# Transformer block: gated delta-rule recurrence, windowed attention and feed-forward

A Trainium2 kernel in Tile, and a series of changes to it. Each change is traced through the code, then its result is given.

The kernel normalises and modulates 640 tokens, then runs a two-direction delta-rule recurrence, attention, gating and a feed-forward stage, with FP32 operands split into high and low F32R parts for many of the matmuls. The recurrence is driven by Python generators: five `prep` generators build triangular inverses on Vector, Scalar and PE, `step` generators carry the state, and `dense` supplies projection units that write v_d, qk_d, gt_d, g_d and mod2. Each `slot` call resumes the generators it is given, then pending finishing work, then one dense unit. Inside that region PE keeps the order in which the code issues its instructions, while the other engines take ready work by priority. Tiles come from tagged pools, and a new tile of a tag whose slots are all held waits until one of them is released.

## The inputs

The reference program's inputs, by name, type and shape:

~~~text
x_prompt: float32 [1, 128, 1024]
x_sample: float32 [1, 512, 1024]
c: float32 [1, 1024]
cache_na_k: float32 [1, 1, 8, 128, 64]
cache_na_v: float32 [1, 1, 8, 128, 64]
state_delta: float32 [1, 1, 2, 8, 64, 64]
c_ctx: float32 [1024]
w_ada: float32 [1, 1024, 6144]
b_ada: float32 [1, 6144]
norm_pre1: float32 [1, 1024]
norm_post1: float32 [1, 1024]
norm_pre2: float32 [1, 1024]
norm_post2: float32 [1, 1024]
w_in: float32 [1, 1024, 5664]
conv_w: float32 [1, 5, 1536]
a_log: float32 [1, 2, 8]
dt_bias: float32 [1, 2, 8]
dn_norm: float32 [1, 64]
na_rpb: float32 [1, 8, 15, 31]
w_ao: float32 [1, 512, 1024]
w_do: float32 [1, 512, 1024]
w_out: float32 [1, 1024, 1024]
w_ff1: float32 [1, 1024, 4096]
w_ff2: float32 [1, 4096, 1024]
~~~

## The kernel

This version passes the check below. Parts that the changes do not touch are left out, as marked.

~~~python
from contextlib import ExitStack
import numpy as np
import concourse.bass as bass
import concourse.tile as tile
from concourse import mybir
from concourse._compat import with_exitstack
F32 = mybir.dt.float32
F32R = mybir.dt.float32r
BF16 = mybir.dt.bfloat16
I32 = mybir.dt.int32
AF = mybir.ActivationFunctionType
ALU = mybir.AluOpType
AX = mybir.AxisListType
PSUM = bass.MemoryType.PSUM
P = 128
D = 1024
KT = 8
T = 640
HP = 4
EPS = 1e-6
NEG = -1e30
TILES = [(0, 128), (128, 128), (256, 128), (384, 128), (512, 128)]
HALVES = [(0, 320), (320, 320)]
FILL = ("qv", "vqmqmqmqmqmqmqmgmgagagagagagagaggagggggg")
PAIRS = [(0, 0), (1, 4), (2, 3), (3, 2), (4, 1)]
_CW = {}
def _const_arrays():
    p = np.arange(128)
    loc = p % 64
    same = (p[:, None] // 64) == (p[None, :] // 64)
    f64 = np.arange(64)
    packs = [
        [
            ("ident", np.eye(128)),
            ("mv_le", loc[:, None] <= f64[None, :]),
            ("mv_lt", loc[:, None] < f64[None, :]),
            ("mv_ge", loc[:, None] >= f64[None, :]),
            ("neg_up", NEG * (loc[:, None] > f64[None, :])),
            ("neg_lo", NEG * (loc[:, None] < f64[None, :])),
            ("blk", (loc[:, None] // 16) == np.arange(4)[None, :]),
            ("blk2", ((p[:, None] % 32) // 16) == np.arange(2)[None, :]),
            ("s16", (p[:, None] % 16) < np.arange(16)[None, :]),
            ("i16", (p[:, None] % 16) == np.arange(16)[None, :]),
            ("sel", (p[:, None] % 32) == np.arange(2)[None, :]),
        ],
        [
            ("m_gt", same & (p[:, None] > p[None, :])),
            ("m_ge", same & (p[:, None] >= p[None, :])),
            ("m_lt", same & (p[:, None] < p[None, :])),
            ("m_le", same & (p[:, None] <= p[None, :])),
            ("sel32", (p[:, None] % 32) == np.arange(32)[None, :]),
            ("h0", np.repeat(p[:, None] < 64, 128, 1)),
            ("h1", np.repeat(p[:, None] >= 64, 128, 1)),
        ],
    ]
    res = []
    for i, parts in enumerate(packs):
        off = 0
        out = []
        for n, a in parts:
            a = np.asarray(a, np.float32)
            _CW[n] = (i, off, a.shape[1])
            off += a.shape[1]
            out.append(a)
        res.append(np.ascontiguousarray(np.concatenate(out, 1)))
    return res
_CONST = _const_arrays()
def _rope_tables():
    nf = 16
    inv = np.float32(10000.0) ** (-np.arange(nf, dtype=np.float32) / np.float32(nf))
    pos = np.arange(512)
    cos = np.zeros((64, 512), np.float32)
    sin = np.zeros((64, 512), np.float32)
    for half, pp in ((0, pos // 64), (1, pos % 64)):
        ang = pp.astype(np.float32)[None, :] * inv.astype(np.float32)[:, None]
        c, s = np.cos(ang), np.sin(ang)
        cos[half * 32 : half * 32 + 16] = c
        cos[half * 32 + 16 : half * 32 + 32] = c
        sin[half * 32 : half * 32 + 16] = -s
        sin[half * 32 + 16 : half * 32 + 32] = s
    return np.concatenate([np.tile(cos, (2, 1)), np.tile(sin, (2, 1))], 1).astype(np.float32)
@with_exitstack
def body(ctx: ExitStack, tc: tile.TileContext, I, O, dbg=None):
    nc = tc.nc
    dbg = dbg or {}
    V, S, G, PE = nc.vector, nc.scalar, nc.gpsimd, nc.tensor
    def dump(name, ap):
        if name in dbg:
            nc.sync.dma_start(dbg[name], ap)
    cpool = ctx.enter_context(tc.tile_pool(name="cpool", bufs=1))
    wpool = ctx.enter_context(tc.tile_pool(name="wpool", bufs=4))
    pp = ctx.enter_context(tc.tile_pool(name="pp", bufs=2, space=PSUM))
    def ps_mm():
        return pp.tile([P, 512], F32, tag="mm", name="ps_mm", bufs=2)
    def ps_tp():
        return pp.tile([P, 512], F32, tag="tp", name="ps_tp", bufs=2)
    def ps_tb():
        return pp.tile([P, 512], F32, tag="tb", name="ps_tb", bufs=1)
    tcnt = [0]
    def ps_t3():
        tcnt[0] += 1
        return ps_tp() if tcnt[0] % 3 else ps_tb()
    def ps_st(i):
        return pp.tile([P, 512], F32, tag=f"st{i}", name=f"ps_st{i}", bufs=1)
    cst = [cpool.tile([P, _CONST[0].shape[1]], F32, tag="cst", name="cst"), None]
    nc.scalar.dma_start(cst[0], I["consts0"])
    def C(n):
        i, o, w = _CW[n]
        return cst[i][:, o : o + w]
    ident = C("ident")
    def newton_rsqrt(pool, x, n, tag, post=1.0):
        y = pool.tile([P, n], F32, tag=tag + "y", name=tag + "y")
        t = pool.tile([P, n], F32, tag=tag + "t", name=tag + "t")
        i = pool.tile([P, n], I32, tag=tag + "i", name=tag + "i")
# ... lines 115 to 126 left out
    def load_raw(src, pool=None, tag="raw"):
        pool = pool or (rawp if tag == "raw" else (wpool, 4))
        raw = pool[0].tile([P, 1024], F32, tag=tag, name="raw", bufs=pool[1])
        with tc.issue_after(behind[0]) if behind else ExitStack():
            lastd[0] = nc.sync.dma_start(raw, src).ins
        return raw
    def split(raw, kt, n, pool=None, eng=V):
        pool = pool or wpool
        hi = pool.tile([P, 1024], F32R, tag="whi", name="whi")
        lo = pool.tile([P, 1024], F32R, tag="wlo", name="wlo")
        S.copy(hi, raw)
        eng.tensor_tensor(lo, raw, hi.bitcast(F32), op=ALU.subtract)
        return [x.rearrange("p (k n) -> p k n", k=kt) for x in (hi, lo)]
    def load_w(src, kt, n, pool=None, eng=V):
        return split(load_raw(src), kt, n, pool, eng)
    def load_tok(src, n, pool=None):
        kt = 1024 // n
        res = []
        for i in range(src.shape[-1] // 1024):
            hi, lo = load_w(src[:, i * 1024 : i * 1024 + 1024], kt, n, pool)
            res += [(hi[:, j], lo[:, j]) for j in range(kt)]
        return res
    def mm3(out, pairs):
        n = len(pairs)
        for i, (ah, al, bh, bl) in enumerate(pairs):
            PE.matmul(out, ah, bh, start=(i == 0), stop=False)
            PE.matmul(out, ah, bl, start=False, stop=False)
            PE.matmul(out, al, bh, start=False, stop=(i == n - 1))
    csl = cpool.tile([P, KT, 32], F32, tag="csl", name="csl")
    b_ada = cpool.tile([P, 48], F32, tag="b_ada", name="b_ada")
    npre = cpool.tile([P, 16], F32, tag="npre", name="npre")
    mod1 = cpool.tile([P, 2, 8, 2], F32, tag="mod1", name="mod1")
    mod2 = cpool.tile([P, 2, 8, 2], F32, tag="mod2", name="mod2")
    g_d = tc.dram_tile([2, 2, D], F32, name="g_d")
    with tc.tile_pool(name="small0", bufs=1) as sp0:
        c2 = sp0.tile([P, 16], F32, tag="c2", name="c2")
# ... lines 163 to 165 left out
        th0 = sp0.tile([P, 16], F32, tag="th0", name="th0")
# ... lines 167 to 170 left out
    def ada_rows(c, pool):
        raws = [load_raw(I["w_ada"][c, :, i * 1024 : i * 1024 + 1024], tag=t).rearrange("p (k n) -> p k n", k=4)
                for i, t in enumerate(("whi", "wlo") if pool is gp else ("raw", "raw"))]
        ps = ps_mm()
        for k in range(KT):
            g = k % 4
            PE.matmul(ps[32 * g : 32 * g + 32, :256], csl[:, k, :], raws[k // 4][:, g, :],
                      start=(k < 4), stop=(k >= 4), tile_position=(0, 32 * g))
        rows = pool.tile([P, 256], F32, tag="gth", name="adarow", bufs=3)
        S.copy(rows, ps[:, :256])
        return rows
    def ada_cols(rows, kk, dst, bcol, nsel, pool):
        pc = ps_mm()
        for i in range(2):
            PE.matmul(pc[:, 2 * i : 2 * i + 2], rows[:, i * 128 : i * 128 + 128], C("sel"), start=True, stop=True)
        V.tensor_scalar(dst[:, 0, kk], pc[:, 0:2], b_ada[:, bcol + kk : bcol + kk + 1], None, op0=ALU.add)
        t = pool.tile([P, 2], F32, tag="adat", name="adat", bufs=2)
        V.tensor_scalar(t, pc[:, 2:4], b_ada[:, bcol + 8 + kk : bcol + 9 + kk], 1.0, op0=ALU.add, op1=ALU.add)
        V.tensor_scalar(dst[:, 1, kk], t, npre[:, nsel * 8 + kk : nsel * 8 + kk + 1], None, op0=ALU.mult)
    def ada_gate(rows, which, j, pool):
        pc = ps_mm()
        PE.matmul(pc[:2, :256], C("sel"), rows, start=True, stop=True)
        gb, gn = [pool.tile([2, 256], F32, tag="gth", name="gbn", bufs=3) for i in range(2)]
        for i, x in enumerate((gb, gn)):
            nc.sync.dma_start(x, I["gate_c"][which, j, i])
        V.tensor_tensor(gb, gb, pc[:2, :256], op=ALU.add)
        V.tensor_tensor(gb, gb, gn, op=ALU.mult)
        nc.sync.dma_start(g_d[which, :, j * 256 : j * 256 + 256], gb)
    def gate_bcast(which, pool):
        gB = pool.tile([P, 2, D], F32, tag="gB", name="gB", bufs=1)
        for r in range(2):
            nc.scalar.dma_start(gB[:, r], g_d[which, r : r + 1, :].to_broadcast([P, D]))
        return gB
    hctx = ExitStack()
    hpool = hctx.enter_context(tc.tile_pool(name="hpool", bufs=1))
    hhi = hpool.tile([P, KT, T], F32R, tag="hhi", name="hhi")
    hlo = hpool.tile([P, KT, T], F32R, tag="hlo", name="hlo")
    gctx = ExitStack()
    gp = gctx.enter_context(tc.tile_pool(name="gp", bufs=3, side="right", reuse_waits="tile"))
    rctx = ExitStack()
    tk = rctx.enter_context(tc.tile_pool(name="tk", bufs=1))
    ba = tk.tile([P, 5, 32], F32, tag="ba", name="ba")
    kqS = tk.tile([P, 2, HP, 644], F32, tag="kqS", name="kqS")
    kt = tk.tile([P, 5, 512], F32, tag="kt", name="kt")
    vt = tk.tile([P, 5, 512], F32, tag="vt", name="vt")
    beta = tk.tile([P, 5, 16], F32, tag="beta", name="beta")
    ghi = tk.tile([P, 5, 16], F32R, tag="ghi", name="ghi")
    glo = tk.tile([P, 5, 16], F32R, tag="glo", name="glo")
    E4 = tk.tile([P, 4, 5, 8], F32, tag="E4", name="E4")
    bp = tk.tile([P, 5, 16], F32, tag="bp", name="bp")
    EgS = tk.tile([P, 10, 2, 4], F32, tag="EgS", name="EgS")
    SX = tk.tile([P, 10, 6, 8], F32, tag="SX", name="SX")
    rq2 = tk.tile([P, 10, 8], F32, tag="rq2", name="rq2")
# ... lines 224 to 227 left out
    cv = cvx.enter_context(tc.tile_pool(name="cv", bufs=1, side="right", reuse_waits="tile"))
    rawp[:] = [cv, 4]
    cst[1] = cv.tile([P, _CONST[1].shape[1]], F32, tag="cst1", name="cst1")
    dnw = cv.tile([P, 512], F32, tag="dnw", name="dnw")
    ab = cv.tile([P, 64], F32, tag="ab", name="ab")
    cw = cv.tile([P, 60], F32, tag="cw", name="cw")
    with tc.tile_pool(name="xp", bufs=1, side="right") as xp:
# ... lines 235 to 239 left out
        with tc.manual_schedule(engines={mybir.EngineType.SP}):
# ... lines 241 to 243 left out
            ss = xp.tile([P, 5, 2], F32, tag="ss", name="ss")
            for a, b in ((0, 2), (2, 4), (4, 5)):
                for t in range(a, b):
                    for i in range(2):
                        sq = xp.tile([P, 512], F32, tag="xsq", name="xsq", bufs=2)
                        S.activation(sq, xh[i][:, t], AF.Square, accum_out=ss[:, t, i : i + 1])
                ms = xp.tile([P, 2], F32, tag="ms", name="ms", bufs=2)[:, : b - a]
# ... lines 251 to 262 left out
            AHEAD = 2
            for kk in range(KT + AHEAD):
# ... lines 265 to 274 left out
                hf = xp.tile([P, T], F32, tag="sq", name="hf", bufs=3)
# ... lines 276 to 293 left out
    def tok_pairs(t, w):
        a, n = TILES[t]
        return [(hhi[:, k, a : a + n], hlo[:, k, a : a + n], *w[k]) for k in range(KT)]
    def feat_pairs(whi, wlo, half):
        a, w = HALVES[half]
        return [(whi[:, k], wlo[:, k], hhi[:, k, a : a + w], hlo[:, k, a : a + w]) for k in range(KT)]
    TS = [0] + [132 + 128 * t for t in range(4)]
    rawp[:] = [cv, 4]
    behind.append(lastd[0])
    for t in range(5):
        ps = zps[t]
        zz = cv.tile([P, 512], F32, tag="zz", name="zz", bufs=2)
        zt = cv.tile([P, 512], F32, tag="zt", name="zt", bufs=2)
# ... lines 307 to 310 left out
    wba = cv.tile([P, KT, 32], F32, tag="wba", name="wba")
    with tc.issue_after(lastd[0]):
        nc.sync.dma_start(wba, I["w_ba"])
    baT = cv.tile([P, T], F32, tag="baT", name="baT")
# ... lines 315 to 330 left out
    t1 = cv.tile([P, 5, 16], F32, tag="t1", name="t1")
    t2 = cv.tile([P, 5, 16], F32, tag="t2", name="t2")
    t3 = cv.tile([P, 5, 16], F32, tag="t3", name="t3")
# ... lines 334 to 344 left out
    po = cv.tile([P, 5, 16], F32, tag="po", name="po")
# ... lines 346 to 351 left out
    gg = cv.tile([P, 5, 16], F32, tag="gg", name="gg")
# ... lines 353 to 357 left out
    mskr = tk.tile([P, 3, 128], F32R, tag="mskr", name="mskr")
    MR = {}
# ... lines 360 to 378 left out
    cb = cbx.enter_context(tc.tile_pool(name="cb", bufs=1, side="right", reuse_waits="tile"))
    SF, SB = [cb.tile([P, 5, 6, 8], F32, tag=n, name=n) for n in ("SF", "SB")]
# ... lines 381 to 383 left out
    cvb = [cb.tile([P, 648], F32, tag=f"cvb{i}", name=f"cvb{i}") for i in range(2)]
# ... lines 385 to 388 left out
    ss = cb.tile([P, 5, 8], F32, tag="ss", name="ss")
    vT = cb.tile([P, HP, 644], F32, tag="vT", name="vT")
    o, _ = _CW["h0"][1:]
    halves2 = cst[1][:, o + 127 : o + 129]
    for x in range(3):
        sT = (kqS[:, 1], kqS[:, 0], vT)[x]
        pss = ps_tb() if x == 0 else None
        for hp in range(HP):
# ... lines 397 to 405 left out
            y = cb.tile([P, 644], F32, tag="y", name="y", bufs=2)
# ... lines 407 to 410 left out
            ty = cb.tile([P, 644], F32, tag="ty", name="ty", bufs=1)
            S.activation(ty, y, AF.Tanh, scale=0.5)
            V.scalar_tensor_tensor(sT[:, hp], ty, 1.0, y, op0=ALU.add, op1=ALU.mult)
            if x == 0:
                s2 = cb.tile([P, 644], F32, tag="s2", name="s2", bufs=2)
# ... lines 416 to 418 left out
        for t in range(5) if x else ():
# ... lines 420 to 424 left out
            else:
                S.copy(kt[:, t], ps)
                s2 = cb.tile([P, 644], F32, tag="s2", name="s2", bufs=2)[:, :512]
                S.activation(s2, ps, AF.Square)
                V.tensor_reduce(ss[:, t], s2.rearrange("p (h d) -> p h d", h=8), axis=AX.X, op=ALU.add)
        if x < 2:
            s4 = cb.tile([P, 40], F32, tag="s4", name="s4")
# ... lines 432 to 461 left out
    dp = dpx.enter_context(tc.tile_pool(name="dp", bufs=1, side="right", reuse_waits="tile"))
    dn = dctx.enter_context(tc.tile_pool(name="dn", bufs=1, reuse_waits="tile"))
    rawp[:] = [gp, 2]
    idb = dn.tile([P, 128], BF16, tag="idb", name="idb")
    V.tensor_copy(idb, ident)
    negb = dn.tile([P, 2, 64], BF16, tag="negb", name="negb")
    V.tensor_copy(negb[:, 0], C("neg_up"))
    V.tensor_copy(negb[:, 1], C("neg_lo"))
    YZb = [[dn.tile([P, 512], F32, tag=f"YZ{d}{i}", name=f"YZ{d}{i}") for i in range(2)] for d in range(2)]
# ... lines 471 to 473 left out
    def bch(ap):
        return ap.unsqueeze(2).to_broadcast([P, 8, 64])
    def bcm(name):
        return C(name).unsqueeze(1).to_broadcast([P, 8, 64])
    def h8(ap):
        return ap.rearrange("p (h d) -> p h d", h=8)
    def tmp(name):
        return dp.tile([P, 512], F32, tag="tmp", name=name, bufs=2)
    def transpose4(src, out, ps=None):
        ps = ps_tp() if ps is None else ps
        for hp in range(HP):
            PE.transpose(ps[:, hp * 128 : hp * 128 + 128], src[:, hp * 128 : hp * 128 + 128], ident)
        S.copy(out.rearrange("p a b -> p (a b)"), ps)
    def decay(m, d, mv, stat, lower):
        ps = ps_tb() if (m, d) == (0, 1) else ps_tp()
        for i, g in enumerate((ghi, glo)):
            W = dp.tile([P, 512], F32R, tag="W", name="W", bufs=2)
            G.tensor_tensor(h8(W), bcm(mv), bch(g.bitcast(F32)[:, m, d * 8 : d * 8 + 8]), op=ALU.mult)
            PE.matmul(ps, MR[stat], W, start=(i == 0), stop=False)
        PE.matmul(h8(ps), idb, negb[:, lower].unsqueeze(1).to_broadcast([P, 8, 64]), start=False, stop=True)
        Dm = tmp("Dm")
        S.activation(Dm, ps, AF.Exp)
        return Dm
    def hq_view(ap):
        return ap.rearrange("p (a q d) -> p q a d", a=4, q=2)
    HS = [slice(0, 64), slice(64, 128)]
    def grams(m):
        res = [ps_tp().rearrange("p (i a d) -> p i a d", i=2, a=4) for hq in range(2)]
        for hp in range(HP):
            for par in range(2):
                a = TS[m] + 64 * par
                for hq, hs in enumerate(HS):
                    PE.matmul(res[hq][HS[par], :, hp], kqS[hs, 0, hp, a : a + 64], kqS[hs, :, hp, a : a + 64], start=True, stop=True)
        return res
    QD = [slice(32 * i, 32 * i + 32) for i in range(4)]
    seen = set()
    gr_d = tc.dram_tile([4, P, 1024], F32, name="gr_d")
    def prep(mf, mb, buf):
        U = dp.tile([P, 2, 512], F32, tag="U", name="U", bufs=2)
        KQD = []
        gr = None
        for d, m in ((0, mf), (1, mb)):
            known = m in seen
            if not known:
                seen.add(m)
            Dm = decay(m, d, "mv_le" if d == 0 else "mv_lt", "m_gt" if d == 0 else "m_ge", 0)
            DB = tmp("DB")
            G.tensor_tensor(h8(DB), h8(Dm), bch(bp[:, m, d * 8 : d * 8 + 8]), op=ALU.mult)
            if d == 1:
                yield
                Dm = decay(m, 1, "mv_ge", "m_lt", 1)
            if gr is None or mf != mb:
                gst = dp.tile([P, 2, 2, 4, 64], F32, tag="gst", name="gst")
                if known:
                    nc.scalar.dma_start(gst.rearrange("p q i a d -> p (q i a d)"), gr_d[m - 1])
                    gr = [gst[:, hq] for hq in range(2)]
                else:
                    gr = grams(m)
                    if mf != mb:
                        for hq in range(2):
                            S.copy(gst[:, hq], gr[hq])
                        nc.scalar.dma_start(gr_d[m - 1], gst.rearrange("p q i a d -> p (q i a d)"))
            for hq in range(2):
                V.tensor_tensor(hq_view(U[:, d])[:, hq], gr[hq][:, 0], hq_view(DB)[:, hq], op=ALU.mult)
            kq = dn.tile([P, 512], F32, tag="KQD", name=f"KQD{d}", bufs=4)
            for hq in range(2):
                V.tensor_tensor(hq_view(kq)[:, hq], gr[hq][:, 1], hq_view(Dm)[:, hq], op=ALU.mult)
            KQD.append(kq)
            if d == 0:
                yield
        U5 = U.rearrange("p d (h b c) -> p b (d h) c", h=8, b=4)
        Ud = dp.tile([P, 16, 16], F32, tag="Ud", name="Ud")
        V.tensor_scalar(Ud, U5[:, 0], C("blk")[:, 0:1], None, op0=ALU.mult)
        for b in range(1, 4):
            V.scalar_tensor_tensor(Ud, U5[:, b], C("blk")[:, b : b + 1], Ud, op0=ALU.mult, op1=ALU.add)
        V.tensor_tensor(Ud, Ud, C("s16").unsqueeze(1).to_broadcast([P, 16, 16]), op=ALU.mult)
        Y = dp.tile([P, 16, 16], F32, tag="Yd", name="Yd")
        V.tensor_copy(Y, C("i16").unsqueeze(2).to_broadcast([P, 16, 16]))
        for q in range(15, 0, -1):
            w = 16 - q
            tq = dp.tile([P, 16, 16], F32, tag="tq", name="tq")
            V.stream_shuffle(tq[:, q:, :].rearrange("p c u -> p (c u)"), Y[:, q:, :].rearrange("p c u -> p (c u)"),
                             [q] * 16 + [16 + q] * 16)
            V.tensor_tensor(tq[:, q:, :], tq[:, q:, :], Ud[:, :, q].unsqueeze(1).to_broadcast([P, w, 16]), op=ALU.mult)
            V.tensor_tensor(Y[:, q:, :], Y[:, q:, :], tq[:, q:, :], op=ALU.subtract)
        Yp = dp.tile([P, 16, 32], F32, tag="Yp", name="Yp", bufs=2)
        Yx = Y.rearrange("p c u -> p u c")
        for b in range(2):
            V.tensor_scalar(Yp[:, :, 16 * b : 16 * b + 16], Yx, C("blk2")[:, b : b + 1], None, op0=ALU.mult)
        Zp = dp.tile([P, 16, 32], F32, tag="Zp", name="Zp", bufs=2)
        flat = lambda t: t.rearrange("p u c -> p (u c)")
        V.transpose(flat(Zp), flat(Yp))
        yield
        pg_ = ps_tb()
        for u in range(16):
            d, h = u // 8, u % 8
            for qd in range(4):
                c0 = h * 64 + 32 * (qd % 2)
                PE.matmul(pg_[QD[qd], u * 32 : u * 32 + 32], U[32 * qd : 32 * qd + 16, d, c0 : c0 + 32],
                          Zp[32 * qd : 32 * qd + 16, u], start=True, stop=True, tile_position=(32 * qd, 32 * qd))
        Gm = dp.tile([P, 16, 32], F32, tag="Gm", name="Gm")
        S.copy(flat(Gm), pg_)
        yield
        pc_ = ps_tb()
        for u in range(16):
            for qd in range(4):
                PE.matmul(pc_[QD[qd], u * 32 : u * 32 + 32], Gm[QD[qd], u], Yp[QD[qd], u], start=True, stop=True,
                          tile_position=(32 * qd, 32 * qd))
        V.tensor_tensor(Yp[:, :, 16:32], Yp[:, :, 16:32], pc_.rearrange("p (u c) -> p u c", u=16)[:, :, 16:32], op=ALU.subtract)
        Zp = dp.tile([P, 16, 32], F32, tag="Zp", name="Zp", bufs=2)
        V.transpose(flat(Zp), flat(Yp))
        yield
        pg2 = ps_tb()
        for u in range(16):
            d, h = u // 8, u % 8
            for par in range(2):
                r1, r2 = QD[2 * par], QD[2 * par + 1]
                PE.matmul(pg2[r2, u * 32 : u * 32 + 32], U[r1, d, h * 64 + 32 : h * 64 + 64], Zp[r1, u], start=True, stop=True,
                          tile_position=(64 * par, 64 * par + 32))
        Gm = dp.tile([P, 16, 32], F32, tag="Gm", name="Gm")
        for par in range(2):
            r2 = QD[2 * par + 1]
            S.copy(flat(Gm)[r2], pg2[r2])
        yield
        pc2 = ps_tb()
        for h in range(8):
            for par in range(2):
                r1, r2 = QD[2 * par], QD[2 * par + 1]
                PE.matmul(pc2[r1, h * 32 : h * 32 + 32], Gm[r2, h], Yp[r2, h], start=True, stop=True,
                          tile_position=(64 * par + 32, 64 * par))
                PE.matmul(pc2[r2, h * 32 : h * 32 + 32], Yp[r2, 8 + h], Gm[r2, 8 + h], start=True, stop=True,
                          tile_position=(64 * par + 32, 64 * par + 32))
        YZ = [YZb[d][buf] for d in range(2)]
        for qd in range(4):
            c0 = 32 * (qd % 2)
            V.tensor_copy(h8(YZ[0])[QD[qd], :, c0 : c0 + 32], Yp[QD[qd], 0:8])
            S.copy(h8(YZ[1])[QD[qd], :, c0 : c0 + 32], Zp[QD[qd], 8:16])
        for par in range(2):
            r1, r2 = QD[2 * par], QD[2 * par + 1]
            S.activation(h8(YZ[0])[r1, :, 32:64], pc2[r1, :256].rearrange("p (h c) -> p h c", h=8), AF.Copy, scale=-1.0)
            S.activation(h8(YZ[1])[r2, :, 0:32], pc2[r2, :256].rearrange("p (h c) -> p h c", h=8), AF.Copy, scale=-1.0)
        prs.append(dict(YZ=YZ, KQD=KQD, m=(mf, mb)))
    def halves(si, m):
        a = si % 2
        return [(slice(64 * a, 64 * a + 64), m[0]), (slice(64 - 64 * a, 128 - 64 * a), m[1])]
    def rhs(si, m):
        r = dn.tile([P, 512], F32, tag="r", name="r", bufs=2)
        for d, (sl, mm) in enumerate(halves(si, m)):
            G.tensor_tensor(h8(r)[sl], h8(vt[:, mm])[sl], bch(SX[:, si, 4])[sl], op=ALU.mult)
        return r
    def step(si, pr, r, st, first, last=False):
        m = pr["m"]
        St = st[0]
        hv = halves(si, m)
        ts = [h[0] for h in hv]
        fx = [SX[:, si, i] for i in range(6)]
        def bhq(f, hq):
            return f[:, hq::2].unsqueeze(2).to_broadcast([P, 4, 64])
        if St is not None:
            ps = [ps_st(2 * hq).rearrange("p (i a d) -> p i a d", i=2, a=4) for hq in range(2)]
            for i in range(2):
                for hp in range(HP):
                    for d in range(2):
                        a = TS[m[d]] + ts[d].start
                        for hq, hs in enumerate(HS):
                            PE.matmul(ps[hq][ts[d], i, hp], kqS[hs, i, hp, a : a + 64], St[hs, d, hp], start=True, stop=True)
            kS = dn.tile([P, 512], F32, tag="kS", name="kS", bufs=1)
# ... lines 641 to 649 left out
        if not last:
            vd = dn.tile([P, 512], F32, tag="vd", name="vd", bufs=1)
            V.tensor_tensor(h8(vd), h8(pv), bch(fx[1]), op=ALU.mult)
        vn = dn.tile([P, 512], F32, tag="vn", name="vn", bufs=1)
        V.tensor_tensor(h8(vn), h8(pv), bch(fx[0]), op=ALU.mult)
        if St is not None:
            qS = dn.tile([P, 512], F32, tag="qS", name="qS", bufs=1)
            for hq in range(2):
                V.tensor_tensor(hq_view(qS)[:, hq], ps[hq][:, 1], bhq(fx[3], hq), op=ALU.mult)
        if not last:
            Sn = dn.tile([P, 2, HP, 64], F32, tag="S", name="S", bufs=2)
# ... lines 661 to 663 left out
        ot = dn.tile([P, 512], F32, tag="ot", name="ot", bufs=2)
# ... lines 665 to 699 left out
    def finish_o(ot, hv, rq, rq2):
        fz = dn.tile([P, 512], F32, tag="fz", name="fz")
        S.activation(fz, ot, AF.Square)
        s8 = dn.tile([P, 8], F32, tag="fs8", name="fs8", bufs=2)
# ... lines 704 to 708 left out
        zt = dn.tile([P, 512], F32, tag="fzt", name="fzt")
# ... lines 710 to 716 left out
        oT = dn.tile([P, HP, 128], F32, tag="fzt", name="oT")
# ... lines 718 to 721 left out
    def fill_v(c):
        w = load_tok(I["w_v"][c], 256)
        cs = slice(c * 256, c * 256 + 256)
        for t in range(5):
            ps = ps_mm()
            mm3(ps[:, :256], tok_pairs(t, w))
            vv = gp.tile([P, 320], F32, tag="gth", name="vv")
            S.copy(vv[:, :256], ps[:, :256])
            nc.sync.dma_start(v_d[t, :, cs], vv[:, :256])
            if t == 0:
                nc.sync.dma_start(O["vc"][:, cs], vv[:, :256])
            yield
    def fill_qk(i):
        hp, mi = i // 2, i % 2
        whi, wlo = load_w(I["w_qk"][i], KT, 128)
        for half in range(2):
            ps = ps_mm()
            mm3(ps[:, :320], feat_pairs(whi, wlo, half))
            vv = gp.tile([P, 320], F32, tag="gth", name="qk")
            S.activation(vv, ps[:, :320], AF.Copy, scale=(-0.125 if mi == 0 else 1.0))
            nc.sync.dma_start(qk_d[hp, mi, :, half * 320 : half * 320 + 320], vv)
            if mi == 1 and half == 0:
                nc.sync.dma_start(O["kc"][hp], vv[:, 0:128])
            yield
    def fill_gate(j):
        whi, wlo = load_w(I["w_gate"][j], KT, 128)
        for half in range(2):
            th = gp.tile([P, 320], F32, tag="gth", name="gth")
            ps = ps_mm()
            mm3(ps[:, :320], feat_pairs(whi, wlo, half))
            S.activation(th, ps[:, :320], AF.Tanh, scale=0.5)
            nc.sync.dma_start(gt_d[j, :, half * 320 : half * 320 + 320], th)
            yield
    def fill_mod(i):
        rows = ada_rows(8 + i, gp)
        yield lambda: ada_cols(rows, i, mod2, 24, 1, gp)
    def fill_ada(i):
        rows = ada_rows(16 + i, gp)
        yield lambda: ada_gate(rows, i // 4, i % 4, gp)
    def dense(kinds):
        cnt = cnts
        fns = dict(v=fill_v, q=fill_qk, g=fill_gate, m=fill_mod, a=fill_ada)
        late = None
        for ch in kinds:
            i = cnt[ch]
            cnt[ch] += 1
            for new in fns[ch](i):
                if late:
                    late()
                late = new
                yield
        if late:
            late()
    cnts = dict.fromkeys("vqgma", 0)
    prs, fin = [], []
    def ahead(offset, *gens):
        with tc.high_priority(offset=offset):
            for g in gens:
                next(g, None)
    for _ in dense(FILL[0]):
        pass
    with tc.manual_schedule(engines={mybir.EngineType.PE}):
        units = dense(FILL[1])
        fins = []
        def slot(*parts):
            for off, g in parts:
                ahead(off, g)
            fins.extend(fin)
            fin.clear()
            for f in fins:
                ahead(3000, f)
            ahead(4000, units)
        preps = [prep(*PAIRS[n], n % 2) for n in range(5)]
        for n in (0, 1):
            for _ in range(3):
                slot((3000, preps[n]))
        for _ in range(4):
            slot()
        for _ in range(4):
            slot((3000, preps[0]))
        st = [None]
        r = rhs(0, PAIRS[0])
        for n in range(5):
            P1, P2 = [preps[i] if i < 5 else iter(()) for i in (n + 1, n + 2)]
            for a in range(2):
                si = 2 * n + a
                s_ = step(si, prs[n], r, st, (a == 0) if n == 0 else n <= 2, si == 9)
                for i in range(0 if st[0] is not None else 1, 3):
                    slot((5000, s_))
                    if i == 1 and si < 9:
                        with tc.high_priority(offset=4500):
                            r = rhs(si + 1, PAIRS[(si + 1) // 2])
                    if n == 4 and i == 2:
                        slot()
            if n == 0:
                so, si_ = [x.rearrange("(e k) (a q v) -> q k e a v", e=2, q=2, v=64) for x in (O["st"], I["state"])]
                for d in range(2):
                    for hq, hs in enumerate(HS):
                        nc.scalar.dma_start(so[hq, :, d], st[0][hs, d])
                st[0] = dn.tile([P, 2, HP, 64], F32, tag="S", name="S0", bufs=2)
                for d in range(2):
                    for hq, hs in enumerate(HS):
                        nc.scalar.dma_start(st[0][hs, d], si_[hq, :, d])
            if n < 3:
                slot((3000, P2))
            if n < 4:
                for i in range(4):
                    slot((3000, P1), *([(3000, P2)] if i < 2 else []))
            if n == 3:
                dpx.close()
        for _ in range(3):
            slot()
    for _ in units:
        pass
    dump("od", od_d)
    behind.clear()
    dctx.close()
    rctx.close()
    lctx = ExitStack()
    mctx = ExitStack()
    mb = mctx.enter_context(tc.tile_pool(name="mb", bufs=1, reuse_waits="tile"))
    brh = [None, mb.tile([P, HP, T], F32R, tag="aoh", name="aoh")][::-1]
    brl = [None, mb.tile([P, HP, T], F32R, tag="aol", name="aol")][::-1]
    dop = mb.tile([P, KT, T], F32, tag="dop", name="dop")
    mg = mctx.enter_context(tc.tile_pool(name="mg", bufs=1, reuse_waits="tile"))
    mcx = ExitStack()
    mc = mcx.enter_context(tc.tile_pool(name="mc", bufs=1, reuse_waits="tile"))
    with (
        tc.tile_pool(name="at0", bufs=2, side="right", reuse_waits="tile") as at0,
        tc.tile_pool(name="at", bufs=2, side="right", reuse_waits="tile") as at,
    ):
        def load_vw(hp):
            vw = at.tile([P, 4, 2, 256], F32, tag="vw", name="vw", bufs=1)
            for b in range(4):
                for kt in range(2):
                    nc.scalar.dma_start(vw[:, b, kt], v_rc[4 * kt : 4 * kt + 4, W0[b] : W0[b] + 32, hp * 128 : hp * 128 + 256])
            return vw
# ... lines 859 to 861 left out
        rope = at0.tile([P, 1024], F32, tag="rope", name="rope", bufs=1)
        nc.scalar.dma_start(rope, I["rope"])
        ckT = at0.tile([P, HP, 128], F32, tag="ckT", name="ckT", bufs=1)
        nc.scalar.dma_start(ckT, I["ckT"])
        cvt = at0.tile([P, 512], F32, tag="cvt", name="cvt", bufs=1)
        nc.scalar.dma_start(cvt, I["cv"])
        vctx = at0.tile([P, 512], F32, tag="vctx", name="vctx", bufs=1)
        nc.scalar.dma_start(vctx, v_d[0])
        bias = [at0.tile([P, 384], F32, tag=f"bias{i}", name=f"bias{i}", bufs=1) for i in range(4)]
# ... lines 871 to 874 left out
        for hp in range(HP):
# ... lines 876 to 878 left out
            for mi in range(2):
                x = at0.tile([P, T], F32, tag=f"qk{mi}", name=f"qk{mi}", bufs=(1, 2)[mi])
                nc.scalar.dma_start(x, qk_d[hp, mi])
                xs = at0.tile([P, 512], F32, tag="xs", name="xs", bufs=1)
                V.stream_shuffle(xs, x[:, 128:640], swap)
                V.tensor_tensor(xs, xs, rope[:, 512:1024], op=ALU.mult)
                if mi == 0:
                    qb = at0.tile([P, T], F32, tag="qb", name="qb")
# ... lines 887 to 896 left out
            for b in range(5):
# ... lines 898 to 912 left out
                for hq, ps in enumerate(sps):
                    h = 2 * hp + hq
                    st = at.tile([P, 8], F32, tag="st", name="st", bufs=4)
                    pr = at.tile([P, 384], F32, tag="pr", name="pr", bufs=3)
                    if b < 4:
# ... lines 918 to 923 left out
                        s = at.tile([P, 384], F32, tag="s", name="s")
# ... lines 925 to 934 left out
                    pT = at.tile([P, 384], F32, tag="pT", name="pT", bufs=3)
# ... lines 936 to 954 left out
    TG = [(0, 3), (3, 5)]
    def by_tile(ap):
        return ap.rearrange("p (t c) -> p t c", c=128)
    octx = ExitStack()
    wo = []
    def load_wo(n, pool):
        for _ in range(n):
            i = len(wo) // 4
            hi, lo = load_w(I["w_out"][i // 2, :, i % 2 * 1024 : i % 2 * 1024 + 1024], 4, 256, pool)
            wo.extend((hi[:, j], lo[:, j]) for j in range(4))
    if True:
        brh[1] = mc.tile([P, HP, T], F32R, tag="doh", name="doh")
        brl[1] = mc.tile([P, HP, T], F32R, tag="dol", name="dol")
        for hp in range(HP):
            raw = mg.tile([P, T], F32, tag="gl", name="oraw", bufs=2)
# ... lines 970 to 972 left out
        for i in (1, 0):
            if i == 0:
                mcx.close()
                gctx.close()
                fr = lctx.enter_context(tc.tile_pool(name="fr", bufs=5, side="right", reuse_waits="tile"))
                rawp[:] = [fr, 5]
                mp = lctx.enter_context(tc.tile_pool(name="mp", bufs=1, side="right", reuse_waits="tile"))
                mhi = mp.tile([P, 5, KT, 128], F32R, tag="mhi", name="mhi")
                mlo = mp.tile([P, 5, KT, 128], F32R, tag="mlo", name="mlo")
                woA = octx.enter_context(tc.tile_pool(name="woA", bufs=3, side="right", reuse_waits="tile"))
            for c in range(4):
# ... lines 984 to 986 left out
                for mi in range(2):
                    j = 2 * c + mi
                    g = mg.tile([P, T], F32, tag="gl", name="gl", bufs=2)
# ... lines 990 to 1006 left out
    h2p = lctx.enter_context(tc.tile_pool(name="h2p", bufs=1, reuse_waits="tile"))
    h2f = h2p.tile([P, 5, KT, 128], F32, tag="h2f", name="h2f")
    with (
        octx,
        tc.tile_pool(name="woB", bufs=5, side="right", reuse_waits="tile") as woB,
        tc.tile_pool(name="my", bufs=2, reuse_waits="tile") as my,
    ):
        gB1 = gate_bcast(0, my)
        load_wo(5, woB)
        for t in range(5):
            r = 0 if t == 0 else 1
            x1 = my.tile([P, D], F32, tag="x1", name="x1")
# ... lines 1019 to 1023 left out
            sy = my.tile([P, 8], F32, tag="sy", name="sy")
            xn = my.tile([P, D], F32, tag="xn", name="xn", bufs=2)
# ... lines 1026 to 1031 left out
            xn = my.tile([P, D], F32, tag="xn", name="xn", bufs=2)
# ... lines 1033 to 1037 left out
            s1 = my.tile([P, 8], F32, tag="s1", name="s1")
            xn = my.tile([P, D], F32, tag="xn", name="xn", bufs=2)
# ... lines 1040 to 1055 left out
    fa = lctx.enter_context(tc.tile_pool(name="ffa", bufs=1, reuse_waits="tile"))
    QN = {(0, 0): "c11", (0, 1): "c12", (1, 0): "c21", (1, 1): "c22"}
    def quad(x, kh, th):
        return x[:, :, 4 * kh : 4 * kh + 4, 64 * th : 64 * th + 64]
    def f_tiles():
        return {q: fa.tile([P, 2, 320], F32, tag=n, name=n) for q, n in QN.items()}
    def sm(name, a=None, b=None):
        x = fa.tile([P, 1024], F32, tag="sm", name=name, bufs=4)
        if a is not None:
            G.tensor_tensor(x, a, b, op=ALU.add)
        return x
    def sm_dram(name, a, b):
        x = sm(name)
        nc.sync.dma_start(x, a)
        nc.gpsimd.dma_start(x, b, accum_op=ALU.add)
        return x
    def ps_ff(i):
        return ps_mm() if i < 2 else ps_st(i - 2)
# ... lines 1074 to 1097 left out
        def prod(raw, B, ps, first=True):
            hi, lo = split(raw, 4, 256)
            for s in range(2):
                fs = slice(s * 128, s * 128 + 128)
                for k in range(4):
                    bh, bl = [t[:, k] if len(t.shape) == 3 else t[:, :, k] for t in B]
                    o = ps[s] if len(bh.shape) == 2 else ps[s].rearrange("p (t c) -> p t c", c=64)
                    PE.matmul(o, hi[:, k, fs], bh, start=(first and k == 0), stop=False, skip_group_check=not first)
                    PE.matmul(o, hi[:, k, fs], bl, start=False, stop=False, skip_group_check=not first)
                    PE.matmul(o, lo[:, k, fs], bh, start=False, stop=(k == 3), skip_group_check=not first)
        def so_far(out, ps):
            for s in range(2):
                S.copy(out[:, s], ps[s])
        def add(out, a, ps):
            for s in range(2):
                V.tensor_tensor(out[:, s], a[:, s], ps[s], op=ALU.add)
        def done(out, op=ALU.min):
            V.scalar_tensor_tensor(out, out, 0.0, out, op0=op, op1=ALU.mult)
# ... lines 1116 to 1140 left out
    def fsplit(hi, lo, x, eng=V, neg=False):
        if neg:
            S.mul(hi, x, -1.0)
            V.scalar_tensor_tensor(lo, x, -1.0, hi.bitcast(F32), op0=ALU.mult, op1=ALU.subtract)
        else:
            S.copy(hi, x)
            eng.tensor_tensor(lo, x, hi.bitcast(F32), op=ALU.subtract)
    def fprompt(c, tl):
        for (fh, th), x in c.items():
            fsplit(*[y[:, 2 * fh : 2 * fh + 2, 64 * th : 64 * th + 64] for y in tl], x[:, :, 0:64])
        return tl
    def fops(c, eng=G):
        res = {"pr": fprompt(c, [fa.tile([P, 4, 128], F32R, tag="pr" + n, name="pr" + n, bufs=2) for n in "hl"])}
        def op(name, x, neg=False):
            tl = [fa.tile([P, 2, 256], F32R, tag=name + n, name=name + n) for n in "hl"]
            fsplit(*tl, x, neg=neg)
            res[name] = tl
# ... lines 1158 to 1170 left out
    def w2(g, kh, nh):
        return I["w_ff2"][2 * g + nh, :, kh * 1024 : kh * 1024 + 1024]
    def w2_raw(g, kh, nh):
        return load_raw(w2(g, kh, nh))
    def collect(dst, ps, first):
        if first:
            S.copy(dst, ps)
        else:
            V.tensor_tensor(dst, dst, ps, op=ALU.add)
# ... lines 1180 to 1185 left out
        def banks():
            return [ps_tb(), ps_st(2)]
        def prod(name, w, ps, dst, first=True, new=False):
            for pair in range(2):
                for k in range(2):
                    ah, al = [t[:, k, pair * 128 : pair * 128 + 128] for t in f[name]]
                    PE.matmul(ps[pair], ah, w[0][:, k], start=(first and k == 0), stop=False, skip_group_check=not first)
                    PE.matmul(ps[pair], ah, w[1][:, k], start=False, stop=False, skip_group_check=not first)
                    PE.matmul(ps[pair], al, w[0][:, k], start=False, stop=(k == 1), skip_group_check=not first)
                collect(R[dst][:, pair], ps[pair], new and g == 0)
        def prompt(n, w0, w1):
            ps = ps_tb()
            mm3(ps, [(f["pr"][0][:, 2 * i + k], f["pr"][1][:, 2 * i + k], w[0][:, k], w[1][:, k])
                     for i, w in enumerate((w0, w1)) for k in range(2)])
            collect(R[4][:, n], ps, g == 0)
# ... lines 1201 to 1218 left out
    tpl = tctx.enter_context(tc.tile_pool(name="tpl", bufs=1, side="right", reuse_waits="tile"))
    q11, q12, q21, q22 = [quad(h2f, *q) for q in ((0, 0), (0, 1), (1, 0), (1, 1))]
    TT = []
    for i, (o, a, b) in enumerate(((q11, q12, q11), (q12, q22, q12), (q22, q22, q11), (q21, q22, q21))):
        if i < 3:
            th = [tpl.tile([P, 4, 320], F32R, tag=f"T{i}{n}", name=f"T{i}{n}") for n in "hl"]
# ... lines 1225 to 1231 left out
    TT = [TT[0], TT[2], TT[1]]
    for g in range(1, 8):
        c = ff1(g)
        if g == 1:
            R = h2p.tile([P, 5, 2, 512], F32, tag="h2f", name="R")
            R = [R[:, i] for i in range(5)]
        if g == 7:
            fl = [x.rearrange("p t k c -> p (t k c)") for x in
                  (mp.tile([P, 5, KT, 128], F32R, tag=n, name="f7") for n in ("mhi", "mlo"))]
# ... lines 1241 to 1249 left out
    with tc.tile_pool(name="fin", bufs=2, side="right", reuse_waits="tile") as fin_:
        gB2 = gate_bcast(1, fin_)
        w = {(kh, nh): split(w2_raw(7, kh, nh), 2, 512) for nh in range(2) for kh in range(2)}
        for blk in (None, (0, 0), (1, 0), (0, 1), (1, 1)):
# ... lines 1254 to 1263 left out
            x1 = fin_.tile([P, D], F32, tag="x1", name="x1")
# ... lines 1265 to 1273 left out
            sq = fin_.tile([P, D], F32, tag="xn", name="fsq2")
            s1 = fin_.tile([P, 8], F32, tag="fs1", name="fs1")
# ... lines 1276 to 1288 left out
_OUT = {"y": (5, P, D), "kc": (HP, P, 128), "vc": (P, 512), "st": (P, 512)}
def _layout(i):
# ... lines 1291 to 1298 left out
    def tiles(w, kt, n):
        N = w.shape[1]
        return w.reshape(kt, P, N // n, n).transpose(2, 1, 0, 3).reshape(N // n, P, kt * n)
# ... lines 1302 to 1323 left out
    a["dn_norm_b"] = np.broadcast_to(np.tile(i["dn_norm"][0], 8), (P, 512))
# ... lines 1325 to 1347 left out
def kernel(**inputs):
# ... lines 1349 to 1353 left out
    for n, v in a.items():
        arrays[f"in_{n}_dram"] = v
        I[n] = nc.dram_tensor(f"in_{n}_dram", v.shape, mybir.dt.from_np(v.dtype), kind="ExternalInput").ap()
    for n, s in _OUT.items():
        O[n] = nc.dram_tensor(f"out_{n}_dram", s, F32, kind="ExternalOutput").ap()
# ... lines 1359 to 1373 left out
~~~

## The check

Each version is built for the chip and then run in the instruction-level simulator with its race detector on. The run must end, and the outputs must be finite and agree with the reference within bounds. A version can fail by a data race (a PSUM bank conflict among them), a semaphore race, a deadlock, NaN or inf, wrong values, a read of memory that it has not written, or a refusal by the build. The simulator fills memory that was never written with NaN and refuses most reads of bytes that still belong to an earlier tile. Tile gives a tile its slot at its first write; tiles of one tag take their slots in the order in which the code first writes them, while other ready work may be reordered; a deadlock over slots is found when the kernel is built.

## Change 1, to the kernel above

~~~diff
--- before.py
+++ after.py
@@ -560,7 +560,7 @@
         Yx = Y.rearrange("p c u -> p u c")
         for b in range(2):
             V.tensor_scalar(Yp[:, :, 16 * b : 16 * b + 16], Yx, C("blk2")[:, b : b + 1], None, op0=ALU.mult)
-        Zp = dp.tile([P, 16, 32], F32, tag="Zp", name="Zp", bufs=2)
+        Zp = dp.tile([P, 16, 32], F32, tag="Zp", name="Zp")
         flat = lambda t: t.rearrange("p u c -> p (u c)")
         V.transpose(flat(Zp), flat(Yp))
         yield
@@ -580,7 +580,7 @@
                 PE.matmul(pc_[QD[qd], u * 32 : u * 32 + 32], Gm[QD[qd], u], Yp[QD[qd], u], start=True, stop=True,
                           tile_position=(32 * qd, 32 * qd))
         V.tensor_tensor(Yp[:, :, 16:32], Yp[:, :, 16:32], pc_.rearrange("p (u c) -> p u c", u=16)[:, :, 16:32], op=ALU.subtract)
-        Zp = dp.tile([P, 16, 32], F32, tag="Zp", name="Zp", bufs=2)
+        Zp = dp.tile([P, 16, 32], F32, tag="Zq", name="Zq")
         V.transpose(flat(Zp), flat(Yp))
         yield
         pg2 = ps_tb()
@@ -795,10 +795,11 @@
         for n in (0, 1):
             for _ in range(3):
                 slot((3000, preps[n]))
-        for _ in range(4):
+        for _ in range(6):
             slot()
         for _ in range(4):
             slot((3000, preps[0]))
+        slot()
         st = [None]
         r = rhs(0, PAIRS[0])
         for n in range(5):
~~~

The change gives prep's first Zp the pool's single buffer, moves the second to its own tag Zq, and adds three slot() calls before the first step. Two things are to be checked: whether the second prep's Zp can wait for the first prep's pg_ matmuls without blocking what they need, and whether each Zq is released before the next prep's transpose writes that tag.

preps[0] and preps[1] are each resumed three times, so both stand just after their first `V.transpose(flat(Zp), flat(Yp))`. Tag Zp has one slot, written by preps[0] and then preps[1]. The readers of a first Zp are the 64 `pg_` matmuls, which preps[0] issues on its fourth resumption. Ahead of them PE has the decay and gram matmuls of preps[1] and fill units, and these take no operand from Zp. Only PE is held to code order, so the transpose of preps[1] can wait while Vector does other ready work. Yp still has two slots, and `pg_` reads only U and Zp of preps[0], so preps[0] goes on to release Zp.

preps[0] writes Zq on its fifth resumption, reads it in `pg2` on its sixth and in the `S.copy` into `YZ[1]` on its seventh, which ends it. preps[1] reaches its fifth inside `for i in range(4):` at n == 0, after that end. Later P2 makes three resumptions per n and writes Zq one n later, after P1 has ended. One Zp slot and one Zq slot are two slots of 2,048 bytes, so the pool does not grow.

Verdict: it passes the check.

Result: the version passed the check.

## Change 2, to the kernel above

~~~diff
--- before.py
+++ after.py
@@ -21,7 +21,7 @@
 NEG = -1e30
 TILES = [(0, 128), (128, 128), (256, 128), (384, 128), (512, 128)]
 HALVES = [(0, 320), (320, 320)]
-FILL = ("qv", "vqmqmqmqmqmqmqmgmgagagagagagagaggagggggg")
+FILL = ("qv", "vqmqmqmqmqmqmqmgmgagagagagagagaggaggggg")
 PAIRS = [(0, 0), (1, 4), (2, 3), (3, 2), (4, 1)]
 _CW = {}
 def _const_arrays():
~~~

The change removes one "g" from the second FILL string, so dense runs fill_gate one time fewer. Two things are to be checked: whether every gt_d[j] block read in the later gating loop is still written by some fill_gate(j), and whether the shorter sequence still runs every late callback of fill_mod and fill_ada before mod2 and g_d are read.

`dense` takes j from `cnt[ch]`, and `cnts` starts every letter at 0. FILL[0] holds no g. The second string now holds 2 in "gmg", 7 in the "ag" pairs, 1 before the last a and 5 after it, which is 15. fill_gate therefore runs for j = 0 to 14, each time writing two halves of 320 columns, one block of 128 by 640. The gating loop runs `for i in (1, 0):`, `for c in range(4):` and `for mi in range(2):`, which is 16 passes, each with its own `g = mg.tile([P, T], F32, tag="gl", name="gl", bufs=2)`. Sixteen blocks are needed and fifteen are written; block 15 is never written.

The letters m and a still occur 8 times each. A callback runs at the first yield of the next unit, the last a is followed by five g, and `for _ in units: pass` drains the rest, so mod2 and g_d are complete.

The load of block 15 brings in 81,920 unwritten elements, which are NaN in the simulator. Nothing in this kernel sets those bytes, so a chip would gate with whatever was there.

Verdict: it produces NaN or inf.

Result: the version produced NaN or inf.

~~~text
NonfiniteError: gt_d_1789 has 81920 nan elements, 100%
~~~

## Change 3, on top of change 1

~~~diff
--- before.py
+++ after.py
@@ -556,7 +556,7 @@
                              [q] * 16 + [16 + q] * 16)
             V.tensor_tensor(tq[:, q:, :], tq[:, q:, :], Ud[:, :, q].unsqueeze(1).to_broadcast([P, w, 16]), op=ALU.mult)
             V.tensor_tensor(Y[:, q:, :], Y[:, q:, :], tq[:, q:, :], op=ALU.subtract)
-        Yp = dp.tile([P, 16, 32], F32, tag="Yp", name="Yp", bufs=2)
+        Yp = dp.tile([P, 16, 32], F32, tag="Yp", name="Yp")
         Yx = Y.rearrange("p c u -> p u c")
         for b in range(2):
             V.tensor_scalar(Yp[:, :, 16 * b : 16 * b + 16], Yx, C("blk2")[:, b : b + 1], None, op0=ALU.mult)
@@ -795,7 +795,7 @@
         for n in (0, 1):
             for _ in range(3):
                 slot((3000, preps[n]))
-        for _ in range(6):
+        for _ in range(4):
             slot()
         for _ in range(4):
             slot((3000, preps[0]))
~~~

The change reduces prep's Yp from two buffers to the pool's one and takes two slot() calls out before preps[0] resumes. Two things are to be checked: whether preps[0] can reach its last read of Yp without anything that waits on preps[1]'s Yp, including through tags Zp and Zq, and whether units left over by fewer slots are still issued before their results are read.

Yp is local to `prep`. Its single slot goes to preps[0], and the `V.tensor_scalar` of preps[1] waits until preps[0] has made its last reads on its seventh resumption: the `pc2` matmuls and the `V.tensor_copy` into `YZ[0]`. On the way there, `pg_` reads a Zp already written, and `pc_` and the subtraction use preps[0]'s own Yp. The second transpose writes Zq, a tag preps[1] first writes on its own fifth resumption, at n == 0 of the main loop. Tag Zp's next tile does wait on preps[1]'s Yp, but its readers, preps[1]'s `pg_` matmuls, follow preps[0]'s end in PE order. So preps[0] releases Yp unaided. In later rounds P2's Yp is written on its third resumption and read by PE only in the next n, after P1 has ended.

FILL[1] yields 5 + 14 + 8 + 8 + 32 = 67 units. Dropping two slots delays each unit by at most two slots. Whatever remains is run by `for _ in units: pass`, which stands before `dctx.close()`, the loads of `v_d[0]` and `qk_d[hp, mi]`, and `gate_bcast(0, my)`.

Verdict: it passes the check.

Result: the version passed the check.

## Change 4, to the kernel above

~~~diff
--- before.py
+++ after.py
@@ -556,7 +556,7 @@
                              [q] * 16 + [16 + q] * 16)
             V.tensor_tensor(tq[:, q:, :], tq[:, q:, :], Ud[:, :, q].unsqueeze(1).to_broadcast([P, w, 16]), op=ALU.mult)
             V.tensor_tensor(Y[:, q:, :], Y[:, q:, :], tq[:, q:, :], op=ALU.subtract)
-        Yp = dp.tile([P, 16, 32], F32, tag="Yp", name="Yp", bufs=2)
+        Yp = dp.tile([P, 16, 32], F32, tag="Yp", name="Yp")
         Yx = Y.rearrange("p c u -> p u c")
         for b in range(2):
             V.tensor_scalar(Yp[:, :, 16 * b : 16 * b + 16], Yx, C("blk2")[:, b : b + 1], None, op0=ALU.mult)
~~~

The change reduces prep's Yp from two buffers to the pool's one, leaving both Zp tiles on a shared two-buffer tag. Two things are to be checked: whether the preceding prep's last read of Yp can be reached without the following prep's Yp or first Zp, given the order of Zp writes, and whether PE's fixed order places no matmul on the new Yp before that read.

Before preps[0] makes its fourth resumption, preps[1] has been traced through its third. The code's first writes are therefore: Yp and first Zp of preps[0], Yp and first Zp of preps[1], then the second Zp of preps[0]. With one Yp slot, the `V.tensor_scalar` of preps[1] waits for preps[0] to release Yp. That release needs the second `V.transpose(flat(Zp), flat(Yp))`, which reads Yp, and the `pc2` matmuls, whose Gm comes from `pg2`, which reads the second Zp. Tag Zp has two slots, so space is there, but tiles of a tag are first written in code order. The second Zp of preps[0] must follow the first Zp of preps[1], which is a transpose of preps[1]'s Yp. The circle is closed: Yp of preps[1], Yp of preps[0], second Zp of preps[0], first Zp of preps[1], Yp of preps[1].

PE's order is not the fault: preps[1] issues `pg_` and `pc_` only in the main loop, after preps[0] has ended. But PE stops at `pg2`, so later steps, decays and fill units stop behind it, with their r, W and weight slots held.

Verdict: it deadlocks.

Result: the version deadlocked.

~~~text
DeadlockException: Deadlock detected!
Tile r_3205 (needed by I-3206, InstTensorTensor from kernel.py::622) is waiting for a slot of tag 'r' (without tag= or offset=, a tile's tag is its name) of pool 'dn' (bufs=2); all of that tag's slots are held by r_2942, r_3009.
Tile W_3432 (needed by I-3433, InstTensorTensor from kernel.py::491) is waiting for a slot of tag 'W' (without tag= or offset=, a tile's tag is its name) of pool 'dp' (bufs=2); all of that tag's slots are held by W_3311, W_3314.
Tile Yd_3595 (needed by I-3596, InstTensorCopy from kernel.py::551) is waiting for a slot of tag 'Yd' (without tag= or offset=, a tile's tag is its name) of pool 'dp' (bufs=1); all of that tag's slots are held by Yd_2412.
[cut]
~~~

## Change 5, on top of change 3

~~~diff
--- before.py
+++ after.py
@@ -580,7 +580,7 @@
                 PE.matmul(pc_[QD[qd], u * 32 : u * 32 + 32], Gm[QD[qd], u], Yp[QD[qd], u], start=True, stop=True,
                           tile_position=(32 * qd, 32 * qd))
         V.tensor_tensor(Yp[:, :, 16:32], Yp[:, :, 16:32], pc_.rearrange("p (u c) -> p u c", u=16)[:, :, 16:32], op=ALU.subtract)
-        Zp = dp.tile([P, 16, 32], F32, tag="Zq", name="Zq")
+        Zp = dp.tile([P, 16, 32], F32, tag="Zp", name="Zp")
         V.transpose(flat(Zp), flat(Yp))
         yield
         pg2 = ps_tb()
@@ -795,11 +795,10 @@
         for n in (0, 1):
             for _ in range(3):
                 slot((3000, preps[n]))
-        for _ in range(4):
+        for _ in range(6):
             slot()
         for _ in range(4):
             slot((3000, preps[0]))
-        slot()
         st = [None]
         r = rhs(0, PAIRS[0])
         for n in range(5):
~~~

The change puts prep's second Zp back on tag Zp, now single-buffered like Yp, and adds two slot() calls before the last four preps[0] resumptions and drops the one after them. Two things are to be checked: whether preps[0]'s second Zp can get its slot when preps[1]'s first Zp precedes it in write order, and whether preps[0] can release Yp without needing preps[1]'s Yp.

Both Zp sites now share one tag with one slot. The code writes it in the order preps[0] first, preps[1] first, preps[0] second, because preps[1] makes its three resumptions before preps[0] makes its fourth. After preps[0]'s `pg_` matmuls the slot is free, but the turn belongs to preps[1]. Its transpose reads preps[1]'s Yp, so preps[0]'s second Zp cannot be written before that Yp is.

Tag Yp also has one slot, held by preps[0]. Among its remaining readers are the second `V.transpose(flat(Zp), flat(Yp))`, the `pc2` matmuls and the copy into `YZ[0]`. The transpose is the very write that waits its turn, and `pc2` needs Gm from `pg2`, which reads that Zp. So preps[1]'s Yp waits for preps[0]'s Yp, which waits for preps[0]'s second Zp, which waits for preps[1]'s Zp and so for preps[1]'s Yp.

A second fault lies behind it: preps[1]'s Zp would hold the only slot until its `pg_`, which PE runs after preps[0]'s `pg2`. It is not reached, since that Zp is never written. Moving the empty slots leaves both orders unchanged.

Verdict: it deadlocks.

Result: the version deadlocked.

~~~text
DeadlockException: Deadlock detected!
Tile r_3248 (needed by I-3249, InstTensorTensor from kernel.py::622) is waiting for a slot of tag 'r' (without tag= or offset=, a tile's tag is its name) of pool 'dn' (bufs=2); all of that tag's slots are held by r_3011, r_3052.
Tile W_3501 (needed by I-3502, InstTensorTensor from kernel.py::491) is waiting for a slot of tag 'W' (without tag= or offset=, a tile's tag is its name) of pool 'dp' (bufs=2); all of that tag's slots are held by W_3367, W_3370.
Tile Yd_3638 (needed by I-3639, InstTensorCopy from kernel.py::551) is waiting for a slot of tag 'Yd' (without tag= or offset=, a tile's tag is its name) of pool 'dp' (bufs=1); all of that tag's slots are held by Yd_2412.
[cut]
~~~

## Change 6, on top of change 1

~~~diff
--- before.py
+++ after.py
@@ -799,7 +799,6 @@
             slot()
         for _ in range(4):
             slot((3000, preps[0]))
-        slot()
         st = [None]
         r = rhs(0, PAIRS[0])
         for n in range(5):
~~~

The change removes the single slot() call between the last resumption of preps[0] and the first rhs and step. Two things are to be checked: whether preps[0] has appended its entry to prs before prs[0] is read, and whether the fill unit that moves later still writes its DRAM or SBUF result before that result is read.

`prep` holds six yields: one after d == 0, one inside d == 1, and four after the first transpose, `pg_`, the second transpose and `pg2`. The seventh resumption therefore runs `prs.append(dict(YZ=YZ, KQD=KQD, m=(mf, mb)))`. preps[0] receives 3 resumptions in `for n in (0, 1):` and 4 from `slot((3000, preps[0]))`, which is 7. The removed `slot()` carried no prep part, so the entry is in the list when `step(si, prs[n], r, st, ...)` is called with n == 0.

The slots left ahead of `r = rhs(0, PAIRS[0])` number 6 + 6 + 4 = 16, and each takes one unit. The v gives units 1 to 5 and each "qm" gives three, so unit 17 is `fill_mod(3)`. It moves into the first slot of the step loop, its `ada_cols` callback follows in unit 18, and later units shift by one slot. By the end of the drain `for _ in units: pass` all 67 units have run. The loads of `v_d[0]` and `qk_d[hp, mi]`, the gating loop and both `gate_bcast` calls stand after it, so each result is written first.

Verdict: it passes the check.

Result: the version passed the check.
